# A change to a kernel

A Trainium2 kernel in Tile. Each change is traced through the code before it is run; then its result is given, and at the end why.

## The inputs

From the reference program:

~~~python
D_MODEL = 2048
BATCH = 1
SEQ = 256
DEPTH = 1
DEC_BATCH = 8
DEC_SEQ = 4
PAST_LEN = 2048
PAGE_SIZE = 128
CONV_DIM = D_MODEL // 2
CONV_GROUPS = 8
CONV_WIDTH = 3
SG_DIM = D_MODEL // 2
SG_GROUPS = 8
SG_HEAD = SG_DIM // SG_GROUPS
CHUNK = 128
D_FF = -(-8 * D_MODEL // (3 * 256)) * 256
N_MOD = 6
EPS = 1e-6
IN_SPLITS = (CONV_DIM, CONV_DIM, CONV_DIM, SG_DIM, SG_DIM, D_MODEL, D_MODEL)
IN_COLS = sum(IN_SPLITS)
kernel_name = "hybrid_shortconv_gmlp_decoder_step"
_drawn_inputs = setup_inputs
def setup_inputs(seed: int = 0) -> dict:
    key = jax.random.key(seed)
    ks = jax.random.split(key, 24)
    nrm = lambda k, shape, scale: jax.random.normal(k, shape, jnp.float32) * scale
    L = DEPTH
    return {
        "x_prompt": nrm(ks[0], (BATCH, SEQ, D_MODEL), 1.0),
        "x_sample": nrm(ks[1], (DEC_BATCH, DEC_SEQ, D_MODEL), 1.0),
        "state_conv": nrm(ks[2], (L, DEC_BATCH, CONV_WIDTH - 1, CONV_DIM), 1.0),
        "c_prompt": nrm(ks[3], (BATCH, D_MODEL), 1.0),
        "c_sample": nrm(ks[4], (DEC_BATCH, D_MODEL), 1.0),
        "g_mix": 1.0 + nrm(ks[5], (L, D_MODEL), 0.02),
        "g_ffn": 1.0 + nrm(ks[6], (L, D_MODEL), 0.02),
        "w_ada": nrm(ks[7], (L, D_MODEL, N_MOD * D_MODEL), 0.5 * D_MODEL ** -0.5),
        "b_ada": nrm(ks[8], (L, N_MOD * D_MODEL), 0.02),
        "w_in": nrm(ks[9], (L, D_MODEL, IN_COLS), D_MODEL ** -0.5),
        "w_conv": nrm(ks[10], (L, CONV_WIDTH, CONV_DIM), CONV_WIDTH ** -0.5),
        "g_v": 1.0 + nrm(ks[11], (L, SG_DIM), 0.02),
        "w_sg": nrm(ks[12], (L, SG_GROUPS, CHUNK, CHUNK), CHUNK ** -0.5),
        "b_sg": 1.0 + nrm(ks[13], (L, SG_GROUPS, CHUNK), 0.02),
        "w_pa": nrm(ks[14], (L, CONV_DIM, D_MODEL), CONV_DIM ** -0.5),
        "w_pb": nrm(ks[15], (L, SG_DIM, D_MODEL), SG_DIM ** -0.5),
        "w_out": nrm(ks[16], (L, D_MODEL, D_MODEL), D_MODEL ** -0.5),
        "w_ffn_in": nrm(ks[17], (L, D_MODEL, 2 * D_FF), D_MODEL ** -0.5),
        "w_ffn_out": nrm(ks[18], (L, D_FF, D_MODEL), D_FF ** -0.5),
        "g_final": 1.0 + nrm(ks[19], (D_MODEL,), 0.02),
    }
def setup_inputs(seed=0):
    import zlib
    import numpy as np
    out = dict(_drawn_inputs(seed))
    spreads = {}
    factors = {'g_ffn': 8.0, 'g_v': 7.889, 'b_sg': 24.519, 'g_final': 8.369}
    for name, (base, spread) in spreads.items():
        noise = np.random.default_rng([zlib.crc32(name.encode()), seed]).standard_normal(out[name].shape)
        drawn = base * np.exp(spread * noise) if base else spread * noise
        out[name] = __import__('jax').numpy.asarray(drawn.astype(out[name].dtype))
    for name, factor in factors.items():
        out[name] = (out[name] * factor).astype(out[name].dtype)
    return out
~~~

## The kernel

This version passes the check below. Parts that the changes do not touch are left out, as marked.

~~~python
from contextlib import ExitStack
import numpy as np
import concourse.bass as bass
from concourse import mybir
F32 = mybir.dt.float32
F32R = mybir.dt.float32r
ALU = mybir.AluOpType
AF = mybir.ActivationFunctionType
P = 128
D = 2048
T = 288
TP = 256
TU = T + 10
NB = 8
NS = 4
NC = 9
DFF = 5632
SLOTS = 93
RAW = 5
SEG = 4
SPB = 4
RAWX = 48
LONG = 40
TOK = 12
GK = 0.7978845608028654
GC = 0.044715
EPS = 1e-6
C_BADA, C_GMIX, C_SEL, C_SELK, C1_END = np.cumsum([0, 96, 16, 36, 18]).tolist()
C_GFFN, C_GFIN, C_WCONV, C_STATE, C_ID, C_MASK, C_MASKS, C2_END = np.cumsum(
    [0, 16, 16, 24, 128, 128, 128, 32]
).tolist()
ADA_UNITS = [
    ("aA", (16, 16, 0, 0), 1, 4),
    ("aB", (17, 17, 1, 1), 3, 2),
    ("aC", (20, 22, 4, 6), 2, 2),
    ("aE", (24, 28, 8, 12), 4, 1),
    ("a2", (32, 36, 40, 44), 4, 1),
    ("a3", (48, 52, 56, 60), 4, 1),
    ("a4", (64, 68, 72, 76), 4, 1),
    ("a5", (80, 84, 88, 92), 4, 1),
]
STREAMS = {
    "wA": (0, 1, 8),
    "wB": (1, 3, 4),
    "wC": (1, 7, 2),
    "wE": (4, 4, 4),
    "wD": (8, 8, 2),
# ... lines 48 to 57 left out
def decoder_kernel(tc, d):
    nc = tc.nc
    with ExitStack() as es:
        def pool(name, bufs=1, **kw):
            return es.enter_context(tc.tile_pool(name=name, bufs=bufs, **kw))
        pc = pool("const")
        pw = pool("wstream")
        pslot = pool("slots", SLOTS)
        ptmp = pool("tmp", 5)
        pps = pool("psum", 4, space=bass.MemoryType.PSUM)
        _body(tc, nc, d, pc, pw, pslot, ptmp, pps)
def _body(tc, nc, d, pc, pw, pslot, ptmp, pps):
    ids = [0]
    def nm(s):
        ids[0] += 1
        return f"{s}_{ids[0]}"
    def const(name, shape, dt=F32):
        return pc.tile(shape, dt, tag=name, name=name)
    def slot(dt=F32, shape=(P, T)):
        return pslot.tile(list(shape), dt, tag="s", name=nm("s"), padded_shape=[P, TU])
    def tmp(n=T):
        return ptmp.tile([P, n], F32, tag="t", name=nm("t"), padded_shape=[P, TU])
    def psmain():
        return pps.tile([P, 512], F32, tag="main", name=nm("pm"), bufs=4)
    def psmisc():
        return pps.tile([P, 512], F32, tag="misc", name=nm("px"), bufs=3)
    def behind(i):
        return tc.issue_after(i.ins) if i is not None else ExitStack()
    class Pinned:
        def __init__(self, eng):
            self.eng, self.on, self.last = eng, True, None
        def __getattr__(self, name):
            f = getattr(self.eng, name)
            def call(*args, **kw):
                with behind(self.last):
                    i = f(*args, **kw)
                if self.on:
                    self.last = i
                return i
            return call
    V, A, G, PE, SY = Pinned(nc.vector), Pinned(nc.scalar), nc.gpsimd, nc.tensor, Pinned(nc.sync)
    ct = const("ct", [P, 16, NC])
    cp1 = const("cp1", [P, C1_END])
    cp = const("cp", [P, C2_END])
    bada = cp1[:, C_BADA : C_BADA + 96]
    gmix = cp1[:, C_GMIX : C_GMIX + 16]
    gffn = cp[:, C_GFFN : C_GFFN + 16]
    gfin = cp[:, C_GFIN : C_GFIN + 16]
    wconv = cp[:, C_WCONV : C_WCONV + 24].rearrange("p (m k) -> p m k", k=3)
    state = cp[:, C_STATE : C_STATE + 128].rearrange("p (m b k) -> p m b k", m=8, k=2)
    ident = const("ident", [P, P])
    mask = cp[:, C_MASK : C_MASK + 128]
    masks = const("masks", [P, 32])
    selk = cp1[:, C_SELK : C_SELK + 18]
    x = const("x", [P, 16, T])
    def load_x(a, b):
        SY.dma_start(x[:, a:b, :], d["x"][:, a:b, :])
    def load_consts():
        SY.dma_start(cp, d["cpack2"])
        SY.dma_start(masks[96:], d["cpack2"][:32, C_MASKS : C_MASKS + 32])
    ones = const("ones", [P, P])
    V.memset(ones, 1.0)
    groups = const("groups", [P, 1])
    G.memset(groups, 0.0)
    for j in range(4):
        G.memset(groups[32 * j : 32 * j + 1, :], 1.0)
    mhalf = const("mhalf", [P, 3])
    V.memset(mhalf, -0.5)
    cs = const("cs", [P, 16, 32])
    V.memset(cs, 0.0)
    ctt = const("ctt", [P, 16, NC])
    def silu():
        A.activation(ctt, ct, AF.Tanh, scale=0.5)
        V.scalar_tensor_tensor(ctt, ctt, 1.0, ct, ALU.add, ALU.mult)
        V.tensor_scalar(cs[:, :, :NC], ctt, 0.5, None, ALU.mult)
    mod = const("mod", [P, 96, NC])
    gm1 = const("gm1", [P, 16, NC])
    gm2 = const("gm2", [P, 16, NC])
    zout = const("zout", [P, 8, 18])
    class SquareSum:
        def __init__(self):
            self.acc, self.last = None, None
        def add(self, a):
            q = tmp() if self.last is not None else ptmp.tile([P, T], F32, tag="acc", name=nm("acc"), bufs=1)
            A.activation(q, a, AF.Square)
            if self.last is not None:
                if self.acc is None:
                    self.acc = self.last
                else:
                    V.tensor_tensor(self.acc, self.acc, self.last, ALU.add)
            self.last = q
    TB = (0, 128, T - P)
    def token_rstd3(ss, n, fill=None):
        r = ptmp.tile([P, 3], F32, tag="r", name=nm("r"), bufs=2)
        if fill:
            e = ptmp.tile([P, 3], F32, tag="e", name=nm("e"), bufs=2)
        sums = []
        if not fill:
            V.tensor_tensor(ss.acc, ss.acc, ss.last, ALU.add)
        for a in (ss.acc, ss.last) if fill else (ss.acc,):
            ps = psmisc()
            for c, t0 in enumerate(TB):
                i = chained(PE.matmul, ps[:, c : c + 1], a[:, t0 : t0 + P], ones[:, 0:1], start=True, stop=True)
            sums.append(ps)
            if fill:
                warm(fill[len(sums) - 1], i)
        if fill:
            V.tensor_scalar(e, sums[0][:, :3], 1.0 / n, EPS, ALU.mult, ALU.add)
            V.scalar_tensor_tensor(r, sums[1][:, :3], 1.0 / n, e, ALU.mult, ALU.add)
        else:
            V.tensor_scalar(r, sums[0][:, :3], 1.0 / n, EPS, ALU.mult, ALU.add)
        G.tensor_tensor(r, r, mhalf, ALU.pow)
        return r
    def rstd_bcast(r):
        ps = psmisc()
        for c, t0 in enumerate(TB):
            S["bc"] = PE.matmul(
                ps[:, t0 : t0 + P], r[:, c : c + 1].to_broadcast([P, P]), ident, start=True, stop=True
            )
        return ps[:, :T]
    def sam(ap):
        return ap.rearrange("p (b s) -> p b s", s=NS)
    def bc4(ap):
        return ap.unsqueeze(2).to_broadcast([P, NB, NS])
    def turn(t, n=T):
        return t[:, :n].rearrange("p (a b) -> p b a", a=2)
    def halves(t, n=T):
        return t[:, :n].rearrange("p (a b) -> p a b", a=2)
    def parity(t, n=T):
        return t[:, :n].rearrange("p (b a) -> p a b", a=2)
    def upper(a, n=T):
        hi = slot(F32R, (P, n))
        A.copy(halves(hi, n), parity(a, n))
        return hi
    def lower(a, hi, n=T):
        lo = slot(F32R, (P, n))
        V.tensor_tensor(halves(lo, n), parity(a, n), halves(hi.bitcast(F32), n), ALU.subtract)
        return lo
    def split(a, n=T):
        hi = upper(a, n)
        return hi, lower(a, hi, n)
    def normed(kt, rb):
        t = slot()
        V.tensor_tensor(t, x[:, kt, :], rb, ALU.mult)
        return t
    def in_order(i):
        if S["strict"]:
            S["pe"] = i
        return i
    def chained(op, *args, **kw):
        with behind(S.get("pe")):
            return in_order(op(*args, **kw))
    def warm(n, after=None):
        ps = psmisc()
        with behind(after):
            for _ in range(n):
                PE.matmul(ps[:, :P], ones, ones, start=True, stop=True)
    def scaled(k, gm, columns):
        a = tmp(TU)
        A.activation(a[:, :TP], x[:, k, :TP], AF.Copy, scale=gm[:, k, 0:1])
        G.tensor_tensor(sam(a[:, TP:T]), sam(x[:, k, TP:]), bc4(gm[:, k, 1:]), ALU.mult)
        columns(a[:, T : T + NC])
        G.memset(a[:, T + NC :], 0.0)
        return split(a, TU)
    class Modulate:
        def __init__(self, k, gm, sh0, rb, out):
            self.k, self.gm, self.sh0, self.rb, self.out = k, gm, sh0, rb, out
        def norm(self):
            self.t = normed(self.k, S[self.rb])
        def affine(self):
            k, gm, sh, t = self.k, self.gm, self.sh0 + self.k, self.t
            h = self.h = tmp()
            A.activation(h[:, :TP], t[:, :TP], AF.Identity, bias=mod[:, sh, 0:1], scale=gm[:, k, 0:1])
            G.tensor_tensor(sam(h[:, TP:]), sam(t[:, TP:]), bc4(gm[:, k, 1:]), ALU.mult)
            S["aff"] = G.tensor_tensor(sam(h[:, TP:]), sam(h[:, TP:]), bc4(mod[:, sh, 1:]), ALU.add)
        def high(self):
            self.hi = upper(self.h)
        def low(self):
            self.out[self.k] = (self.hi, lower(self.h, self.hi))
    def modulate(ks, get, gm, sh0, out):
        hs, his = {}, {}
        def affine(k, t):
            h = tmp()
            A.activation(
                h[:, :TP], t[:, :TP], AF.Identity, bias=mod[:, sh0 + k, 0:1], scale=gm[:, k, 0:1]
            )
            G.tensor_tensor(sam(h[:, TP:]), sam(t[:, TP:]), bc4(gm[:, k, 1:]), ALU.mult)
            S["aff"] = G.tensor_tensor(sam(h[:, TP:]), sam(h[:, TP:]), bc4(mod[:, sh0 + k, 1:]), ALU.add)
            hs[k], his[k] = h, upper(h)
        def finish_(k):
            out[k] = (his[k], lower(hs[k], his[k]))
# ... lines 249 to 257 left out
    def residual(m, ps, gt0):
        t = tmp()
        V.tensor_tensor(sam(t[:, TP:]), sam(ps[:, TP:T]), bc4(mod[:, gt0 + m, 1:]), ALU.mult)
        V.scalar_tensor_tensor(x[:, m, :TP], ps[:, :TP], mod[:, gt0 + m, 0:1], x[:, m, :TP], ALU.mult, ALU.add)
        V.tensor_tensor(x[:, m, TP:], t[:, TP:], x[:, m, TP:], ALU.add)
    def gelu2(a):
        q = tmp()
        A.activation(q, a, AF.Square)
        V.tensor_scalar(q, q, GC, 1.0, ALU.mult, ALU.add)
        V.tensor_tensor(q, q, a, ALU.mult)
        A.activation(q, q, AF.Tanh, scale=GK)
        V.scalar_tensor_tensor(a, q, 1.0, a, ALU.add, ALU.mult)
    class Step:
        defer = False
        after, lead = None, 0
        raw = None
        parts = None
    class Ada(Step):
        cur = {}
        apart = False
        def __init__(self, unit, blk):
            self.name, self.fb, self.nq, self.nk = unit
            self.blk = blk
        def load(self):
            self.ks = 2 if self.fb[0] == self.fb[1] else 1
            if self.apart:
                self.raw = [slot(shape=(P, 256)) for _ in range(8)]
                for i, t in enumerate(self.raw):
                    SY.dma_start(t, d[self.name][self.blk][:, 256 * i : 256 * i + 256])
                return
            n = self.nk * 512 * self.nq // self.ks
            self.raw = pw.tile([P, n], F32, tag="raw", name=nm("raw"), bufs=RAW, padded_shape=[P, 2048])
            SY.dma_start(self.raw, d[self.name][self.blk])
        def split(self):
            pass
        def run(self):
            w, ks = self.nq * 128, self.ks
            if self.blk == 0:
                Ada.cur[self.name] = pps.tile([P, 512], F32, tag="ada", name=nm("ada"), bufs=1)
            acc = Ada.cur[self.name]
            for k, h in [(k, h) for k in range(self.nk // ks) for h in range(1 + self.apart)]:
                for j in range(4):
                    kt = self.blk * self.nk + k * ks + j % ks
                    o = (k * 4 + j) * w
                    c = slice(256 * h, 256 * h + 256) if self.apart else slice(0, w)
                    with behind(S.get("pe")):
                        self.last = in_order(
                            PE.matmul(
                                acc[32 * j : 32 * j + 32, c],
                                cs[:, kt, :],
                                self.raw[2 * j + h] if self.apart else self.raw[:, o : o + w],
                                start=(kt < ks),
                                stop=(kt >= 16 - ks),
                                tile_position=(0, 32 * j),
                                skip_group_check=True,
                            )
                        )
            if (self.blk + 1) * self.nk == 16 and not self.defer:
                self.tail()
        def tail(self):
            self.out()
            self.fin()
        def out(self):
            w = self.nq * 128
            self.ev = ptmp.tile([P, 512], F32, tag="ev", name=nm("ev"), bufs=1)
            A.copy(self.ev[:, :w], Ada.cur[self.name][:, :w])
        def fin(self, pe=lambda op, *args, **kw: op(*args, **kw)):
            w, ks, ev = self.nq * 128, self.ks, self.ev
            ps = psmisc()
            if ks == 1:
                for q in range(self.nq):
                    pe(PE.transpose, ps[:, 128 * q : 128 * q + 128], ev[:, 128 * q : 128 * q + 128], ident)
                ng, pv = 4, ps[:, :w].rearrange("p (q j i) -> p q j i", j=4, i=32)[:, :, :, :NC]
            else:
                c = 2 * NC
                for q in range(self.nq):
# ... lines 334 to 343 left out
    class Blk(Step):
        def __init__(self, name, idx, rhs, sink, n=T):
            self.name, self.idx, self.rhs, self.sink, self.n = name, idx, rhs, sink, n
            self.k0, self.nk, self.nm = STREAMS[name]
            n = self.nk * self.nm
            self.per = -(-n // -(-n // SEG))
            self.segs = [(s, min(n, s + self.per)) for s in range(0, n, self.per)]
            self.his, self.parts, self.then = [], [], {}
            self.cuts = self.mate = self.wide = None
            self.apart = False
        def load(self, at=0, n=None):
            size = self.nk * self.nm * 128
            if self.apart:
                self.raw = [slot(shape=(P, 256)) for _ in range(0, size, 256)]
                for i, t in enumerate(self.raw):
                    SY.dma_start(t, d[self.name][self.idx][:, 256 * i : 256 * i + 256])
                return
            if self.mate is not None:
                self.raw = self.mate.both[:, size:]
            elif at == 0:
                self.both = pw.tile([P, self.wide or size], F32, tag="raw", name=nm("raw"), bufs=RAW, padded_shape=[P, 2048])
                self.raw = self.both[:, :size]
            a, b = at * 128, (size if n is None else (at + n) * 128)
            SY.dma_start(self.raw[:, a:b], d[self.name][self.idx][:, a:b])
        def high(self):
            s, e = self.segs[len(self.his)]
            hi = pw.tile([P, (e - s) * 128], F32R, tag="hi", name=nm("hi"), bufs=SPB, padded_shape=[P, SEG * 128])
            for a, b, raw in self.spans(s, e):
                self.cast = A.copy(hi[:, a:b], raw)
            self.his.append(hi)
        def spans(self, s, e):
            if not self.apart:
                return [(0, (e - s) * 128, self.raw[:, s * 128 : e * 128])]
            return [(128 * (i - s), 128 * (i - s) + 256, self.raw[i // 2]) for i in range(s, e, 2)]
        def low(self):
            i = len(self.parts) // self.per
            (s, e), hi = self.segs[i], self.his[i]
            lo = pw.tile([P, (e - s) * 128], F32R, tag="lo", name=nm("lo"), bufs=SPB, padded_shape=[P, SEG * 128])
            for a, b, raw in self.spans(s, e):
                V.tensor_tensor(lo[:, a:b], raw, hi[:, a:b].bitcast(F32), ALU.subtract)
            for i in range(e - s):
                self.parts.append((hi[:, i * 128 : i * 128 + 128], lo[:, i * 128 : i * 128 + 128]))
        def split(self):
            while len(self.his) < len(self.segs):
                self.high()
                self.low()
        def sinks(self, j, ps):
            self.sink(self.idx * self.nm + j, ps)
            for f in self.then.get(j, ()):
                f()
        def run(self):
            cuts = self.cuts or [0, self.nk]
            acc = {}
            for a, b, j in [(a, b, j) for a, b in zip(cuts, cuts[1:]) for j in range(self.nm)]:
                ps = acc[j] if a else acc.setdefault(j, psmain())
                for k in range(a, b):
                    wh, wl = self.parts[j * self.nk + k]
                    ah, al = (turn(t, self.n) for t in self.rhs(self.k0 + k))
                    first, last = k == 0, k == self.nk - 1
                    with behind(S.get("pe")):
                        PE.matmul(ps[:, : self.n], wh, ah, start=first, stop=False)
                    PE.matmul(ps[:, : self.n], wh, al, start=False, stop=False)
                    self.last = in_order(PE.matmul(ps[:, : self.n], wl, ah, start=False, stop=last))
                if b == self.nk:
                    self.sinks(j, ps)
    class FirstBlk(Blk):
        def run(self):
            ah, al = (turn(t, self.n) for t in self.rhs(0))
            cuts = [0] + list(range(2, self.nm + 1))
            for a, b in zip(cuts, cuts[1:]):
                pss = [psmain() for _ in range(a, b)]
                for n in range(3):
                    for i, ps in enumerate(pss):
                        wh, wl = self.parts[a + i]
                        w, r = ((wh, ah), (wl, ah), (wh, al))[n]
                        with behind(S.get("pe")):
                            self.last = in_order(
                                PE.matmul(ps[:, : self.n], w, r, start=n == 0, stop=n == 2)
                            )
                for i, ps in enumerate(pss):
                    self.sinks(a + i, ps)
    class KBlk(Blk):
        def run(self):
            if self.idx == 0:
                S["kps"] = [psmain() if j else psmisc() for j in range(self.nm)]
            nb = 16 // self.nk
            for k in range(self.nk):
                ah, al = (turn(t, TU) for t in self.rhs(self.idx * self.nk + k))
                first, last = self.idx + k == 0, self.idx == nb - 1 and k == self.nk - 1
                for j in range(self.nm):
                    ps = S["kps"][j]
                    wh, wl = self.parts[k * self.nm + j]
                    PE.matmul(ps[:, :TU], wh, ah, start=first, stop=False)
                    PE.matmul(ps[:, :TU], wh, al, start=False, stop=False)
                    self.last = PE.matmul(ps[:, :TU], wl, ah, start=False, stop=last)
                    for f in self.then.get((k, j), ()):
                        f()
            if self.idx == nb - 1:
                for j, ps in enumerate(S.pop("kps")):
                    self.sink(j, ps)
    class Do(Step):
        def __init__(self, f):
            self.f = f
        def load(self):
            pass
        split = load
        def run(self):
            self.f()
    units = {u[0]: u for u in ADA_UNITS}
    def ada(name):
        u = units[name]
        return [Ada(u, b) for b in range(16 // u[3])]
    S = {"strict": True}
    def square(k, eng):
        q = sq[k] = slot()
        if eng is A:
            A.activation(q, x[:, k, :], AF.Square)
        else:
            G.tensor_tensor(q, x[:, k, :], x[:, k, :], ALU.mult)
    def sums1():
        ps = S["sq"] = psmisc()
        with behind(S["pe"]):
            for k in range(16):
                j = k % 4
# ... lines 468 to 477 left out
    def sums1_out():
        q = S["sqo"] = tmp()
        A.copy(q, S["sq"][:, :T])
    def rstd1():
        q = S["sqo"]
        r = S["r1"] = ptmp.tile([P, 3], F32, tag="r", name=nm("r"), bufs=2)
        ps = psmisc()
        with behind(S["pe"]):
            for c, t0 in enumerate(TB):
                i = PE.matmul(ps[:, c : c + 1], q[:, t0 : t0 + P], groups, start=True, stop=True)
        in_order(i)
        V.tensor_scalar(r, ps[:, :3], 1.0 / D, EPS, ALU.mult, ALU.add)
        G.tensor_tensor(r, r, mhalf, ALU.pow)
    def norm1():
        with behind(S["pe"]):
            ps = rstd_bcast(S["r1"])
        in_order(S["bc"])
        S["rb1"] = ptmp.tile([P, T], F32, tag="rb", name=nm("rb"), bufs=1)
        A.copy(S["rb1"], ps)
    def early0():
        a = S["x0"] = tmp(TU)
        G.memset(a[:, T + NC :], 0.0)
        gain1(0, 1)
        V.tensor_scalar(a[:, :TP], x[:, 0, :TP], gm1[:, 0, 0:1], None, ALU.mult)
        V.tensor_tensor(sam(a[:, TP:T]), sam(x[:, 0, TP:]), bc4(gm1[:, 0, 1:]), ALU.mult)
        G.tensor_copy(a[:, T : T + NC], mod[:, 0, :])
        G.tensor_tensor(
            a[:, T + 1 : T + NC], a[:, T + 1 : T + NC], a[:, T : T + 1].to_broadcast([P, NB]), ALU.subtract
        )
        wA[0].high()
        hi = upper(a, TU)
        wA[0].low()
        xe[0] = (hi, lower(a, hi, TU))
        wA[0].high()
        wA[0].low()
    def later():
        S["rbl"] = ptmp.tile([P, T], F32, tag="acc", name=nm("acc"), bufs=1)
        with behind(wB[2].cast):
            A.copy(S["rbl"], S["rb1"])
    def rescale(m0, m1, rb="rb1"):
        def f():
            for m in range(m0, m1):
                a = part[m]
                with behind(S["aff"]):
                    G.tensor_tensor(a[:, :T], a[:, :T], S[rb], ALU.mult)
                G.tensor_tensor(sam(a[:, TP:T]), sam(a[:, TP:T]), bc4(a[:, T + 1 : T + NC]), ALU.add)
        return Do(f)
    xe, sq = {}, {}
    h1 = {}
    def gain1(k0, k1):
        V.scalar_tensor_tensor(
            gm1[:, k0:k1, :],
            mod[:, 16 + k0 : 16 + k1, :],
            1.0,
            gmix[:, k0:k1].unsqueeze(2).to_broadcast([P, k1 - k0, NC]),
            ALU.add,
            ALU.mult,
        )
    ahead = {}
    def norms_ahead(k0, k1):
        return Do(lambda: ahead.update({k: normed(k, S["rb1"]) for k in range(k0, k1)}))
    def mk_h1(k0, k1):
        return Do(lambda: modulate(range(k0, k1), lambda k: ahead.pop(k) if k in ahead else normed(k, S["rb1"]), gm1, 0, h1))
    part = {}
    def sinkA(m, ps):
        n = TU if m < RAWX else T
        part[m] = slot(shape=(P, n))
        if m % 2:
            A.copy(part[m], ps[:, :n])
        else:
            V.tensor_copy(part[m], ps[:, :n])
    def sinkB(m, ps):
        a = part[m]
        if m < RAWX:
            V.scalar_tensor_tensor(a[:, :T], ps[:, :T], a[:, T : T + 1], a[:, :T], ALU.add, ALU.add)
            part[m] = a[:, :T]
        else:
            sinkC(m, ps)
    def sinkC(m, ps):
        V.tensor_tensor(part[m], ps[:, :T], part[m], ALU.add)
    ya, yb, u2 = {}, {}, {}
    vn, wsg = {}, {}
    def sinkD(m, ps):
        a = part[m]
        V.tensor_tensor(a, ps[:, :T], a, ALU.add)
        if 32 <= m < 40:
# ... lines 564 to 574 left out
    def mix_conv(j):
        b, c, hc = part.pop(j), part.pop(8 + j), part.pop(16 + j)
        z = tmp()
        V.tensor_tensor(z, c, hc, ALU.mult)
        V.tensor_copy(zout[:, j, 0:2], z[:, TP - 2 : TP])
        V.tensor_copy(zout[:, j, 2:].rearrange("p (b k) -> p b k", k=2), sam(z[:, TP:])[:, :, 2:])
        zs = ptmp.tile([P, NB, 6], F32, tag="zs", name=nm("zs"), bufs=2)
# ... lines 582 to 584 left out
        w = [wconv[:, j, k : k + 1] for k in range(3)]
        V.tensor_scalar(o[:, :TP], z[:, :TP], w[2], None, ALU.mult)
        V.scalar_tensor_tensor(o[:, 1:TP], z[:, : TP - 1], w[1], o[:, 1:TP], ALU.mult, ALU.add)
        V.scalar_tensor_tensor(o[:, 2:TP], z[:, : TP - 2], w[0], o[:, 2:TP], ALU.mult, ALU.add)
        os = sam(o[:, TP:])
        V.tensor_scalar(os, zs[:, :, 2:], w[2], None, ALU.mult)
        V.scalar_tensor_tensor(os, zs[:, :, 1:5], w[1], os, ALU.mult, ALU.add)
        V.scalar_tensor_tensor(os, zs[:, :, 0:4], w[0], os, ALU.mult, ALU.add)
# ... lines 593 to 596 left out
    def v_stats():
        r = S["rv"] = token_rstd3(S["accv"], 4096)
        V.tensor_scalar(r, r, 0.5, None, ALU.mult)
        S["gv"] = []
        for i in range(4):
            t = slot(shape=(P, 256))
            SY.dma_start(t, d["gv"][:, 256 * i : 256 * i + 256])
            S["gv"].append(t)
    def v_transpose(i):
        def f():
            rv = S["rv"]
            for tb, t0 in enumerate(TB):
                ps = psmisc()
                for q in range(2):
                    a = part[32 + 2 * i + q]
                    chained(PE.transpose, ps[:, 128 * q : 128 * q + 128], a[:, t0 : t0 + P], ident)
                t = slot(shape=(P, 256))
                s = slice(0, P)
                if tb == 2:
                    G.memset(t, 0.0)
                    s = slice(96, P)
                V.scalar_tensor_tensor(t[s], ps[s, :256], rv[s, tb : tb + 1], S["gv"][i][s], ALU.mult, ALU.mult)
                vn[tb, i] = t
                if tb == 1:
                    G.dma_start(d["o_vp"][:, 256 * i : 256 * i + 256], t)
                if tb == 2:
                    G.dma_start(d["o_vs"][:, 256 * i : 256 * i + 256], t[96:])
            for k in (32 + 2 * i, 33 + 2 * i):
                part.pop(k)
        return f
    def sg_load():
        for i in range(4):
            t = slot(shape=(P, 256))
            SY.dma_start(t, d["wsg"][:, 256 * i : 256 * i + 256])
            tv = t.rearrange("p (g t) -> p g t", g=2)
            G.tensor_tensor(tv, tv, mask.unsqueeze(1).to_broadcast([P, 2, P]), ALU.mult)
# ... lines 633 to 642 left out
        def f():
            w, b = wsg.pop(i)
            pss = []
            for q in range(2):
                ps = psmisc()
                sl = slice(128 * q, 128 * q + 128)
                chained(PE.matmul, ps[:, 0:128], vn[0, i][:, sl], w[:, q, :], start=True, stop=True)
                chained(PE.matmul, ps[:, 128:256], vn[1, i][:, sl], w[:, q, :], start=True, stop=True)
                chained(PE.matmul, ps[:, 256:288], vn[2, i][:, sl], wsg["s"][:, 2 * i + q, :], start=True, stop=True)
                pss.append(ps)
            for q, ps in enumerate(pss):
                gate(2 * i + q, q, b, ps)
            for tb in range(3):
                vn.pop((tb, i))
# ... lines 657 to 671 left out
    m1, mg = {}, {}
    def sink_pa(m, ps):
        a = part.pop(40 + m)
        V.scalar_tensor_tensor(a, a, 1.0, ps[:, :T], ALU.add, ALU.mult)
        m1[m] = a
    def sink_pb(m, ps):
        b = part.pop(56 + m)
        V.scalar_tensor_tensor(b, b, 1.0, ps[:, :T], ALU.add, ALU.mult)
        a = m1.pop(m)
        V.tensor_tensor(a, a, b, ALU.add)
        mg[m] = split(a)
    def half_gt():
        V.tensor_scalar(mod[:, 32:48, :], mod[:, 32:48, :], 0.5, None, ALU.mult)
    def sink_wo(m, ps):
        residual(m, ps, 32)
        if m == 0:
            S["acc2"] = SquareSum()
        S["acc2"].add(x[:, m, :])
        if m == 8:
            V.scalar_tensor_tensor(
                gm2, mod[:, 64:80, :], 1.0, gffn.unsqueeze(2).to_broadcast([P, 16, NC]), ALU.add, ALU.mult
            )
        for k in range(2 * m - 16, 2 * m - 14) if m >= 8 else ():
            xg[k] = scaled(k, gm2, lambda t: G.tensor_copy(t, mod[:, 48 + k, :]))
    h2, xg = {}, {}
    def rstd2():
        S["pe"] = fk[0].last
        S["r2"] = token_rstd3(S["acc2"], D)
        S["pe"] = None
    def norm2():
        with behind(fk[0].last):
            ps = rstd_bcast(S["r2"])
        S["rb2"] = ptmp.tile([P, T], F32, tag="rb", name=nm("rb"), bufs=1)
        A.copy(S["rb2"], ps)
    def mk_h2(k0, k1):
        def f():
            modulate(range(k0, k1), lambda k: normed(k, S["rb2"]), gm2, 48, h2)
        return Do(f)
    act = {}
    def sink_fi(i, ps):
        f, up = i // 2, i % 2
        if not up:
            S["gate"] = ps
            return
        pg = S.pop("gate")
        t = tmp()
        A.activation(t, pg[:, :T], AF.Tanh, scale=0.5)
        V.scalar_tensor_tensor(t, t, 1.0, pg[:, :T], ALU.add, ALU.mult)
        V.scalar_tensor_tensor(t, t, 0.5, ps[:, :T], ALU.mult, ALU.mult)
        act[f] = split(t)
    def sink_fk(i, ps):
        w = ptmp.tile([P, NC], F32, tag="w9", name=nm("w9"), bufs=2)
        A.copy(w, ps[:, T : T + NC])
        t = slot()
        V.tensor_tensor(t, ps[:, :T], S["rb2"], ALU.mult)
        V.tensor_scalar(t[:, :TP], t[:, :TP], w[:, 0:1], None, ALU.add)
        V.tensor_tensor(sam(t[:, TP:]), sam(t[:, TP:]), bc4(w[:, 1:]), ALU.add)
        sink_fi(i, t)
    def sink_fo(q):
        def f(m, ps):
            residual(m, ps, 80)
            if q == 3:
                if m == 0:
                    S["acc3"] = SquareSum()
                S["acc3"].add(x[:, m, :])
                A.activation(x[:, m, :], x[:, m, :], AF.Copy, scale=gfin[:, m : m + 1])
        return f
    def finish():
        ss, n = S["acc3"], TOK
        r = ptmp.tile([P, 3], F32, tag="r", name=nm("r"), bufs=2)
        e = ptmp.tile([P, 3], F32, tag="e", name=nm("e"), bufs=2)
        ps = psmisc()
        def sums(a, o):
            for c, t0 in enumerate(TB):
                chained(PE.matmul, ps[:, o + c : o + c + 1], a[:, t0 : t0 + P], ones[:, 0:1], start=True, stop=True)
        def bank(g, t):
            if g < 2:
                return psmain()
            return psmisc() if t else pps.tile([P, 512], F32, tag="ada", name=nm("ada"), bufs=1)
        banks = {}
        def turns(jobs):
            for q, t in jobs:
                if q % 4 == 0:
                    banks[q // 4, t] = bank(q // 4, t)
                pt = banks[q // 4, t]
                chained(PE.transpose, pt[:, 128 * (q % 4) : 128 * (q % 4) + 128], x[:, q, 128 * t : 128 * t + 128], ident)
# ... lines 758 to 766 left out
        px = psmisc()
        for c, t0 in enumerate(TB):
            chained(PE.matmul, px[:, t0 : t0 + P], r[:, c : c + 1].to_broadcast([P, P]), ident, start=True, stop=True)
        rb = px[:, :T]
        outs = [pw.tile([P, 2048], F32, tag="raw", name=nm("raw"), bufs=RAW, padded_shape=[P, 2048]) for _ in range(2)]
        def place(g, t, a=0, b=512):
            o = 512 * (2 * g + t)
            return outs[o // 2048][:, o % 2048 + a : o % 2048 + b]
        def by_act(g, t, a=0, b=512):
            A.activation(place(g, t, a, b), banks[g, t][:, a:b], AF.Copy, scale=r[:, t : t + 1])
        def by_dve(g, t, a=0, b=512):
            V.tensor_scalar(place(g, t, a, b), banks[g, t][:, a:b], r[:, t : t + 1], None, ALU.mult)
        def store(g0, g1, a=0, b=512):
            w = outs[g0 // 2][:, 1024 * (g0 % 2) : 1024 * (g0 % 2) + 1024 * (g1 - g0)]
            SY.dma_start(
                d["o_t"][:, 2 * g0 : 2 * g1, a:b], w.rearrange("p (c f) -> p c f", f=512)[:, :, a:b]
            )
        def feature_rows(i, j):
            v = x[:, i:j, :]
            V.tensor_tensor(v, v, rb.unsqueeze(1).to_broadcast([P, j - i, T]), ALU.mult)
            SY.dma_start(d["o_y"][:, i - n : j - n, :], v)
        def samples():
            o = outs[1][:, 1024 : 1024 + 32 * n]
            V.tensor_tensor(
                o.rearrange("p (m s) -> p m s", m=n),
                x[:, :n, TP:],
                rb[:, TP:].unsqueeze(1).to_broadcast([P, n, T - TP]),
                ALU.mult,
            )
            SY.dma_start(d["o_s"], o)
        for h in (0, 256):
            by_act(0, 0, h, h + 256)
# ... lines 799 to 808 left out
        feature_rows(14, 16)
    def visits(unit, m, *after):
        return [unit[i : i + m] for i in range(0, len(unit) - m, m)] + [unit[len(unit) - m :] + list(after)]
    def weave(main, side, a, b):
        out, n = [], len(side)
        done = 0
        for i, s in enumerate(main):
            out.append(s)
            want = n if i >= b else max(0, (i - a + 1) * n // (b - a + 1))
            for v in side[done:want]:
                out += v
            done = max(done, want)
        return out
    rh1 = h1.__getitem__
    aA, aB, aC, aE = (ada(n) for n in ("aA", "aB", "aC", "aE"))
    wA = [FirstBlk("wA", 0, xe.__getitem__, sinkA, TU)]
    wA += [Blk("wA", i, xe.__getitem__, sinkA, TU) for i in range(1, RAWX // 8)]
    wA += [Blk("wA", i, rh1, sinkA) for i in range(RAWX // 8, 9)]
    wB = [Blk("wB", i, rh1, sinkB) for i in [*range(RAWX // 4, 18), *range(LONG // 4, RAWX // 4)]]
    wC = [Blk("wC", i, rh1, sinkB) for i in range(LONG // 2)]
    wB[0].cuts, wC[0].cuts = [0, 1, 2, 3], [0, 3, 7]
    wE = [Blk("wE", i, rh1, sinkC) for i in range(LONG // 4, 18)]
    for i in range(1, 7, 2):
        wA[i].wide, wA[i + 1].mate = 2048, wA[i]
    wA[7].apart = wA[8].apart = True
    mo = [Modulate(k, gm1, 0, "rb1", h1) for k in range(16)]
    def at(blk, **acts):
        for j, f in acts.items():
            blk.then.setdefault(int(j[1:]), []).extend(f)
    for b, c in zip(wA, wA[1:]):
        at(b, j1=[c.high], j2=[c.low], j5=[c.high], j6=[c.low])
        c.defer = True
    at(wA[8], j1=[wB[0].high], j2=[wB[0].low], j4=[wB[0].high], j5=[wB[0].low], j6=[wB[0].high], j7=[wB[0].low])
    wA[0].defer = wB[0].defer = True
    def squares(*ks):
        return [lambda k=k, e=(G if k in (6, 7, 8, 9, 10, 12, 14, 15) else A): square(k, e) for k in ks]
    at(wA[0], j3=squares(0), j7=squares(1))
    at(wA[1], j3=squares(2), j7=squares(4))
    at(wA[2], j3=squares(3, 6, 7, 8), j7=squares(5, 9, 10))
    at(wA[3], j3=squares(11, 12, 14, 15), j7=squares(13))
    at(wA[4], j0=[sums1_out], j2=[rstd1])
    at(wA[5], j0=[mo[0].norm], j2=[mo[0].affine], j4=[mo[0].high], j6=[mo[0].low])
    at(wA[7], j0=[aB[-1].tail], j3=[lambda: gain1(1, 4)], j4=[mo[1].affine], j6=[mo[1].high])
    at(wA[8], j0=[mo[1].low], j1=[mo[2].affine], j4=[mo[2].high], j6=[mo[2].low])
    at(wB[5], j0=[aC[-1].tail])
    for u in (aA, aB, aC):
        u[-1].defer = True
    def gain(k0, k1):
        return Do(lambda: gain1(k0, k1))
    def free():
        mo[3].affine()
        mo[3].high()
        mo[3].low()
        V.on = A.on = False
    def norms():
        for k in range(1, 4):
            mo[k].norm()
    steps = [Do(silu), Do(lambda: warm(10)), *aA[:2], Do(lambda: warm(1, aA[1].last)), aA[2]]
    steps += [Do(lambda: warm(2, aA[2].last)), aA[3], Do(lambda: warm(1, aA[3].last)), Do(aA[3].tail), Do(early0)]
    steps += [Do(lambda: warm(5, aA[3].last))] + wA[:4] + aB[:2] + [Do(sums1), wA[4]] + aB[2:4] + [Do(norm1), wA[5]]
    steps += aB[4:6] + [wA[6], Do(norms)] + aB[6:] + wA[7:] + [Do(free), *wB[:2]]
    steps += aC[:2] + [wB[2], Do(later), norms_ahead(4, 8), rescale(LONG, RAWX, "rbl")] + aC[2:4] + wB[3:4] + aC[4:6] + wB[4:5] + aC[6:] + [wB[5], gain(4, 8)]
    steps += [mk_h1(4, 5), wB[6], mk_h1(5, 6), mk_h1(6, 7), wB[7], mk_h1(7, 8), rescale(0, LONG)]
    steps += weave(wC, visits(aE, 4, gain(8, 16)), 2, 15)[:-4]
    steps += [wC[16], wC[17], mk_h1(8, 9), wC[18], mk_h1(9, 10), wC[19], mk_h1(10, 11)]
    for i in range(8):
        steps += [wE[i]] + ([mk_h1(11 + i, 12 + i)] if i < 5 else [])
    steps.append(Do(lambda: [setattr(e, a, None) for e in (V, A, SY) for a in ("on", "last")]))
    def wD(m0, m1):
        return [Blk("wD", i, rh1, sinkD) for i in range(m0 // 2, m1 // 2)]
    d0 = wD(32, 40)
    d0[0].cuts = [0, 6, 8]
    d0 += wD(24, 32)
    for j in range(0, 8, 2):
        d0 += wD(j, j + 2) + wD(8 + j, 10 + j) + wD(16 + j, 18 + j)
    d0 += wD(40, 72)
    d0 += [Blk("pa", i, ya.__getitem__, sink_pa) for i in range(8)]
    d0 += [Blk("pb", i, yb.__getitem__, sink_pb) for i in range(8)]
    wo = [Blk("wo", i, mg.__getitem__, sink_wo) for i in range(16)]
    a2, a3, a4 = ada("a2"), ada("a3"), ada("a4")
    def late(unit):
        unit[-1].tail = unit[-1].out
        return [Do(lambda: unit[-1].fin(chained))]
    def eight(blks):
        for b in blks[1:5]:
            b.apart = True
        return blks
    beside = {20: [Do(sg_load)]}
    for i, v in enumerate(visits(a2, 4) + visits(a3, 4)):
        beside[5 * i + 2] = v
    beside[42], beside[47], beside[57] = [], eight(a4[:8]), eight(a4[8:])
    for i in range(4):
        beside[5 * i + 7].append(Do(v_transpose(i)))
        beside[5 * i + 27].append(Do(spatial(i)))
    beside[7][:0] = [Do(v_stats)]
    beside[22][:0] = late(a2) + [Do(half_gt)]
    beside[42][:0] = late(a3)
    for i, s in enumerate(d0 + wo):
        if s is wo[0]:
            steps.append(Do(lambda: S.update(strict=False, pe=None)))
        steps += [s] + beside.pop(i, [])
    def ffin(q):
        fi = [Blk("fi", i - 4, h2.__getitem__, lambda j, ps: sink_fi(j + 4, ps)) for i in range(max(4, 22 * q), 22 * q + 22)]
        return fi
    def ffout(q):
        return [Blk(f"f{q}", i, act.__getitem__, sink_fo(q)) for i in range(16)]
    fk = [KBlk("fk", i, xg.__getitem__, sink_fk) for i in range(4)]
    fk[0].defer = fk[1].defer = True
    fk[0].then = {(1, 1): [rstd2], (2, 2): [norm2]}
    steps += [Do(fk[0].split), fk[0], Do(lambda: fk[1].split()), mk_h2(0, 6), fk[1], mk_h2(6, 11), fk[2], mk_h2(11, 16), fk[3]]
    a5 = ada("a5")
    steps += weave(ffin(0), [eight(a5[:8]), eight(a5[8:])], 0, 17)
    for q in range(3):
        nxt = ffin(q + 1)
        steps += nxt[:2] + ffout(q) + nxt[2:]
    steps += ffout(3) + [Do(finish)]
    AHEAD = RAW
    n = len(steps)
    stream = [s for s in steps if not isinstance(s, Do)]
    pos = {id(s): i for i, s in enumerate(stream)}
    loads, held = [], []
    order = list(stream)
    for s in [s for s in stream if isinstance(s, Ada) and s.apart]:
        i = order.index(s)
        order.remove(s)
        order.insert(i - 6 + s.blk % 8, s)
    for s in order:
        if isinstance(s, Ada) and s not in aA and not s.apart:
            held.append(s)
        else:
            loads.append(s)
            loads += held
            held = []
    aA[0].load()
    SY.dma_start(ct, d["c"])
    for s in aA[1:]:
        s.load()
    SY.dma_start(cp1, d["cpack1"])
    wA[0].load(0, SEG)
    load_x(0, 1)
    wA[0].load(SEG)
    pieces = {wA[1]: (1, 6), wA[2]: (6, 11), wA[3]: (11, 16)}
    blks = [s for s in stream if isinstance(s, Blk)]
    nxt, cur = 0, 0
    for s in steps:
        if isinstance(s, Do):
            s.run()
            continue
        i = pos[id(s)]
        if i + AHEAD < len(stream):
            nx = loads[i + AHEAD]
            nx.load()
            if nx in pieces:
                load_x(*pieces[nx])
            if nx is wA[3]:
                SY.dma_start(ident, d["cpack2"][:, C_ID : C_ID + P])
            if nx is wC[1]:
                load_consts()
        while (
            nxt < len(blks)
            and blks[nxt].raw is not None
            and nxt <= cur + 1
            and not (blks[nxt].defer and blks[nxt] is not s)
        ):
            blks[nxt].split()
# ... lines 974 to 977 left out
def _pack(w, k0, nk, nmt):
    c = w.shape[1]
    b = w[k0 * P : (k0 + nk) * P].reshape(nk, P, c // (nmt * P), nmt, P)
    return np.ascontiguousarray(b.transpose(2, 1, 3, 0, 4)).reshape(c // (nmt * P), P, nmt * nk * P)
def _feat(v):
    return np.ascontiguousarray(v.reshape(-1, P).T)
def kernel(**inputs):
    import concourse.bacc as _bacc
    import concourse.tile as _tile
    from concourse.bass_utils import run_bass_kernel_spmd as _run
    a = {k: np.asarray(v) for k, v in inputs.items()}
# ... lines 989 to 994 left out
    tt = np.arange(P)
    mask = (tt[:, None] <= tt[None, :]).astype(np.float32)
    r = np.arange(32)
    masks = np.zeros((P, 32), np.float32)
    masks[:32] = (r[:, None] // NS == r[None, :] // NS) & (r[:, None] <= r[None, :])
    sel = np.zeros((P, 36), np.float32)
    selk = np.zeros((P, 18), np.float32)
# ... lines 1002 to 1019 left out
    )
    arr["gv"] = np.ascontiguousarray(np.broadcast_to(a["g_v"][0][None], (P, 1024)))
    arr["bsg"] = np.ascontiguousarray(np.broadcast_to(a["b_sg"][0].reshape(1, 1024), (P, 1024)))
    arr["wsg"] = np.ascontiguousarray(wsg.transpose(2, 0, 1)).reshape(P, 1024)
    ws4 = wsg[:, :NS, :NS].transpose(2, 0, 1)
    arr["wsgs"] = np.ascontiguousarray(np.tile(ws4, (NB, 1, NB))).reshape(32, 256)
    wada = a["w_ada"][0]
    for name, fb, nq, nk in ADA_UNITS:
        w = nq * P
        cols = [wada[:, f * P : f * P + w].reshape(16, P, w) for f in fb]
        if fb[0] == fb[1]:
            s = np.stack([c[j % 2 :: 2] for j, c in enumerate(cols)], 2)
            nk //= 2
        else:
            s = np.stack(cols, 2)
        nb = s.shape[0] // nk
        s = s.reshape(nb, nk, P, 4 * w).transpose(0, 2, 1, 3)
        arr[name] = np.ascontiguousarray(s).reshape(nb, P, nk * 4 * w)
    src = {
        "wA": a["w_in"][0],
        "wB": a["w_in"][0],
        "wC": a["w_in"][0],
        "wE": a["w_in"][0],
        "wD": a["w_in"][0],
# ... lines 1044 to 1060 left out
    for k, v in arr.items():
        d[k] = nc.dram_tensor(f"in_{k}", v.shape, mybir.dt.from_np(v.dtype), kind="ExternalInput").ap()
    for k, s in outs.items():
        d[k] = nc.dram_tensor(k, s, F32, kind="ExternalOutput").ap()
# ... lines 1065 to 1082 left out
~~~

## The check

Each version is built for the chip and then run in the instruction-level simulator with its race detector on. The run must end, and the outputs must be finite and agree with the reference within bounds. A version can fail by a data race, a semaphore race, a deadlock, NaN or inf, wrong values, a read of memory that it has not written, or a refusal by the build. The simulator fills memory that was never written with NaN and refuses most reads of bytes that still belong to an earlier tile. Tile gives a tile its slot at its first write; tiles of one tag take their slots in the order in which the code first writes them, while other ready work may be reordered; a deadlock over slots is found when the kernel is built.

## Change 1, to the kernel above

~~~diff
--- before.py
+++ after.py
@@ -15,7 +15,7 @@
 NS = 4
 NC = 9
 DFF = 5632
-SLOTS = 93
+SLOTS = 91
 RAW = 5
 SEG = 4
 SPB = 4
@@ -125,11 +125,14 @@
     V.memset(mhalf, -0.5)
     cs = const("cs", [P, 16, 32])
     V.memset(cs, 0.0)
+    csr = const("csr", [P, 16, 32], F32R)
+    V.memset(csr.bitcast(F32), 0.0)
     ctt = const("ctt", [P, 16, NC])
     def silu():
         A.activation(ctt, ct, AF.Tanh, scale=0.5)
         V.scalar_tensor_tensor(ctt, ctt, 1.0, ct, ALU.add, ALU.mult)
         V.tensor_scalar(cs[:, :, :NC], ctt, 0.5, None, ALU.mult)
+        V.tensor_scalar(csr[:, :, :], cs, 0.5, None, ALU.mult)
     mod = const("mod", [P, 96, NC])
     gm1 = const("gm1", [P, 16, NC])
     gm2 = const("gm2", [P, 16, NC])
@@ -301,11 +304,16 @@
                     o = (k * 4 + j) * w
                     c = slice(256 * h, 256 * h + 256) if self.apart else slice(0, w)
                     with behind(S.get("pe")):
+                        w_ = self.raw[2 * j + h] if self.apart else self.raw[:, o : o + w]
+                        r_ = self.name == "a2"
+                        if r_:
+                            w_ = pw.tile([P, 512], F32R, tag="hi", name=nm("hi"), bufs=SPB, padded_shape=[P, SEG * 128])
+                            A.copy(w_, self.raw[:, o : o + w])
                         self.last = in_order(
                             PE.matmul(
                                 acc[32 * j : 32 * j + 32, c],
-                                cs[:, kt, :],
-                                self.raw[2 * j + h] if self.apart else self.raw[:, o : o + w],
+                                cs[:, kt, :] if not r_ else csr[:, kt, :],
+                                w_,
                                 start=(kt < ks),
                                 stop=(kt >= 16 - ks),
                                 tile_position=(0, 32 * j),
@@ -365,11 +373,13 @@
                 self.raw = self.both[:, :size]
             a, b = at * 128, (size if n is None else (at + n) * 128)
             SY.dma_start(self.raw[:, a:b], d[self.name][self.idx][:, a:b])
-        def high(self):
+        def high_pool(self):
+            self.high(G.tensor_copy)
+        def high(self, copy=A.copy):
             s, e = self.segs[len(self.his)]
             hi = pw.tile([P, (e - s) * 128], F32R, tag="hi", name=nm("hi"), bufs=SPB, padded_shape=[P, SEG * 128])
             for a, b, raw in self.spans(s, e):
-                self.cast = A.copy(hi[:, a:b], raw)
+                self.cast = copy(hi[:, a:b], raw)
             self.his.append(hi)
         def spans(self, s, e):
             if not self.apart:
@@ -514,8 +524,12 @@
         S["rbl"] = ptmp.tile([P, T], F32, tag="acc", name=nm("acc"), bufs=1)
         with behind(wB[2].cast):
             A.copy(S["rbl"], S["rb1"])
-    def rescale(m0, m1, rb="rb1"):
+    tick = const("tick", [P, 1])
+    def rescale(m0, m1, rb="rb1", pace=None):
         def f():
+            if pace is not None:
+                with behind(S["aff"]):
+                    S["aff"] = G.tensor_copy(tick, part[pace][:, 0:1])
             for m in range(m0, m1):
                 a = part[m]
                 with behind(S["aff"]):
@@ -836,9 +850,11 @@
         for j, f in acts.items():
             blk.then.setdefault(int(j[1:]), []).extend(f)
     for b, c in zip(wA, wA[1:]):
-        at(b, j1=[c.high], j2=[c.low], j5=[c.high], j6=[c.low])
+        first = c.high_pool if c is wA[8] else c.high
+        second = c.high_pool if c in wA[6:] else c.high
+        at(b, j1=[first], j2=[c.low], j5=[second], j6=[c.low])
         c.defer = True
-    at(wA[8], j1=[wB[0].high], j2=[wB[0].low], j4=[wB[0].high], j5=[wB[0].low], j6=[wB[0].high], j7=[wB[0].low])
+    at(wA[8], j1=[wB[0].high_pool], j2=[wB[0].low], j4=[wB[0].high], j5=[wB[0].low], j6=[wB[0].high_pool], j7=[wB[0].low])
     wA[0].defer = wB[0].defer = True
     def squares(*ks):
         return [lambda k=k, e=(G if k in (6, 7, 8, 9, 10, 12, 14, 15) else A): square(k, e) for k in ks]
@@ -867,9 +883,11 @@
     steps += [Do(lambda: warm(2, aA[2].last)), aA[3], Do(lambda: warm(1, aA[3].last)), Do(aA[3].tail), Do(early0)]
     steps += [Do(lambda: warm(5, aA[3].last))] + wA[:4] + aB[:2] + [Do(sums1), wA[4]] + aB[2:4] + [Do(norm1), wA[5]]
     steps += aB[4:6] + [wA[6], Do(norms)] + aB[6:] + wA[7:] + [Do(free), *wB[:2]]
-    steps += aC[:2] + [wB[2], Do(later), norms_ahead(4, 8), rescale(LONG, RAWX, "rbl")] + aC[2:4] + wB[3:4] + aC[4:6] + wB[4:5] + aC[6:] + [wB[5], gain(4, 8)]
-    steps += [mk_h1(4, 5), wB[6], mk_h1(5, 6), mk_h1(6, 7), wB[7], mk_h1(7, 8), rescale(0, LONG)]
-    steps += weave(wC, visits(aE, 4, gain(8, 16)), 2, 15)[:-4]
+    steps += aC[:2] + [wB[2], Do(later), rescale(LONG, RAWX, "rbl")] + aC[2:4] + wB[3:4] + [norms_ahead(4, 8)] + aC[4:6] + wB[4:5] + aC[6:] + [wB[5], gain(4, 8)]
+    steps += [mk_h1(4, 5), wB[6], mk_h1(5, 6), mk_h1(6, 7), wB[7], mk_h1(7, 8), rescale(0, 2, pace=RAWX - 5), rescale(2, 4, pace=RAWX - 3)]
+    paced = [[b] + ([rescale(2 * i + 4, 2 * i + 6, pace=2 * i)] if 2 * i + 6 <= LONG else []) for i, b in enumerate(wC)]
+    for v in weave(paced, [[u] for u in visits(aE, 4, gain(8, 16))], 2, 15)[:-4]:
+        steps += v
     steps += [wC[16], wC[17], mk_h1(8, 9), wC[18], mk_h1(9, 10), wC[19], mk_h1(10, 11)]
     for i in range(8):
         steps += [wE[i]] + ([mk_h1(11 + i, 12 + i)] if i < 5 else [])
@@ -939,9 +957,8 @@
             loads.append(s)
             loads += held
             held = []
-    aA[0].load()
-    SY.dma_start(ct, d["c"])
-    for s in aA[1:]:
+    A.dma_start(ct, d["c"])
+    for s in aA:
         s.load()
     SY.dma_start(cp1, d["cpack1"])
     wA[0].load(0, SEG)
~~~

### Trace

1. The diff, hunk by hunk.
   - `SLOTS` goes from 93 to 91 in tag "s".
   - New const `csr` [128, 16, 32] F32R is memset, then filled in `silu` from `cs`.
   - `Ada.run`, for "a2" only, takes a [128, 512] F32R tile in tag "hi" per matmul, fills it with `A.copy`, and multiplies by `csr`.
   - `Blk.high` takes a copy function, and `high_pool` uses GpSimd.
   - `rescale` gains `pace`, which copies one column into the new const `tick`.
   - Some high casts around wA and wB[0] go to GpSimd.
   - `norms_ahead(4, 8)` moves after wB[3]. `rescale(0, LONG)` is cut into pairs attached to wC blocks.
   - The load of `ct` moves to the ScalarE queue, ahead of all aA loads.

2. Space. `csr` adds 16*32*4 = 2048 bytes per partition and `tick` a padded word. Two slots fewer give back at least 2*298*4 = 2384 bytes. Growth is negligible.

3. Value of `csr`. `ctt` = (tanh(c/2)+1)*c, which is 2*silu(c). `cs` = 0.5*ctt = silu(c). The new line `V.tensor_scalar(csr[:, :, :], cs, 0.5, None, ALU.mult)` halves once more, so `csr` = 0.5*silu(c). Does anything remove the half? "a2" covers mod 32 to 47, and `half_gt` is still run after `late(a2)`, multiplying by 0.5 as before. Nothing printed compensates, although part of `fin` is left out. The product part of the mixer's gate would be half of what it should be. Every element of `csr` is written before "a2" reads it.

4. Operands of the "a2" matmul. The unit has nq = 4, ks = 1 and nk = 1, so w = 512 and k = 0. Each block makes four tiles, j = 0 to 3, each [128, 512], equal to `SEG * 128`. Both operands are F32R. The output is acc[32j : 32j+32, 0:512], one bank, at column tile 32j. The Trainium skill's PSUM page says float32r matmuls force the full column group in the instruction, while the zero region follows the written quadrants. Whether the builder accepts a float32r column tile cannot be settled from that, so a refusal stays possible.

5. Slots of tag "hi". The tag has `bufs=SPB` = 4. Who else holds it where "a2" runs? `beside[2]`, `[7]`, `[12]`, `[17]` hold four "a2" blocks each, beside wD blocks. For wD, nk = 8 and nm = 2, so n = 16, per = 4, and segs are (0,4), (4,8), (8,12), (12,16). One wD block therefore needs four "hi" tiles, the whole tag.

6. Code order at the first visit. The driver's `while` splits blocks as long as `nxt <= cur + 1`, raw is loaded and the block is not deferred or is the current step. The lines that advance `cur` are left out. With `cur` naming the current block, d0[3] is split before d0[2] runs. If `cur` advances on completion, the loop reached at step a2[0] can split d0[4] too. Both readings have d0[3].split() before a2[0].run(). With AHEAD = 5, d0[3] has been loaded, and wD blocks are not deferred.

7. First writes of "hi" are therefore d0[2] hi 0..3, d0[3] hi 0..3, then a2[0]'s tile for j = 0. The d0[2] tiles free as its matmuls finish, and d0[3] takes the same four slots. The a2 tile for j = 0 then needs a d0[3] tile to be released.

8. When is d0[3] hi 0 released? After its last reader, a matmul in d0[3].run(). That run is emitted after the a2 visit, and each weight's first matmul there is under `with behind(S.get("pe"))`. Is the chain active? `S["strict"]` starts True and becomes False only at wo[0], far later. `in_order` stores each a2 matmul in `S["pe"]`, so the first matmul of d0[3] is held behind the last matmul of a2[3]. That matmul follows a2[0]'s first one, which reads the tile filled by `A.copy(w_, ...)`.

9. The ring: copy into the a2 tile waits for the release of d0[3] hi 0; that release waits for d0[3] matmuls; those wait for the a2 matmuls by the issue edge; those wait for the copy. Could the scheduler give the a2 tile a slot before d0[3]'s? First writes of one tag follow code order, so no. Splitting d0[4] as well would only lengthen the queue in front. The old code had no such ring, since a2 read `self.raw` from tag "raw" directly.

10. The wC weave. `paced` attaches `rescale(2i+4, 2i+6)` while 2i+6 <= 40, i.e. i = 0 to 17. The first two calls cover parts 0..3; i = 0 covers 4, 5; i = 15 covers 34, 35; i = 16 and 17 cover 36..39. The side visits are all placed by main index 15, so `[:-4]` drops paced[16] to paced[19]. The next line adds bare `wC[16], wC[17]`. Parts 36 to 39 are thus never multiplied by `rb1` nor given their shift differences, although sinkB adds to them. That is a second wrong value.

11. Pace reads. `part[43]` and `part[45]` exist from sinkA, and `part[2*i]` is read after wC[i]'s sink. `tick` is written by GpSimd only and never read. Each pair attached to wC[0] to wC[15] is rescaled before the wC block two places later uses it. This closes.

12. GpSimd casts. `high_pool` reads SBUF raw and writes SBUF F32R, so no PSUM operand appears. `later` uses `wB[2].cast`, still from the default `A.copy`, so its issue edge stays on ScalarE. The `ct` load has its own tile, and `silu` depends on it through tracked accesses.

13. Ranking. Steps 3 and 10 give wrong values if the kernel runs. The ring of steps 7 to 9 is met earlier, when slots are allotted at build, and holds on every schedule. A builder refusal of the float32r column tile would come sooner but is unsupported by a stated rule. The forecast is a deadlock over the four "hi" slots.

Verdict before the run: it deadlocks (chance of passing: 2 in 100).

### Result

The version deadlocked.

~~~text
DeadlockException: Deadlock detected!
Tile zs_1028_5019 (needed by I-5020, InstTensorCopy from kernel.py::93) is waiting for a slot of tag 'zs' of pool 'tmp' (bufs=2); all of that tag's slots are held by zs_959_4697, zs_965_4742.
Tile s_899_4433 (needed by I-4434, InstDMACopy from kernel.py::93) is waiting for a slot of tag 's' of pool 'slots' (bufs=91); all of that tag's slots are held by s_101_414, s_104_422, s_107_430, s_113_444, s_115_450, s_118_458, s_121_466, s_128_505, s_131_513, s_134_521, s_139_536, s_141_542, s_143_548, s_146_556, s_149_564, s_159_596, s_162_604, s_165_612, s_169_624, s_171_630, s_174_638, s_177_646, s_181_656, s_189_682, s_191_688, s_194_697, s_197_706, s_199_712, s_201_718, s_204_727, s_207_736, s_215_762, s_219_776, s_222_785, s_225_794, s_227_801, s_230_811, s_233_820, s_237_831, s_240_83 [cut]
Tile raw_820_3976 (needed by I-3977, InstDMACopy from kernel.py::93) is waiting for a slot of tag 'raw' of pool 'wstream' (bufs=5); all of that tag's slots are held by raw_748_3609, raw_761_3683, raw_776_3769, raw_791_3857, raw_806_3945.
Tile hi_807_3947 (needed by I-3948, InstTensorCopy from kernel.py::93) is waiting for a slot of tag 'hi' of pool 'wstream' (bufs=4); all of that tag's slots are held by hi_792_3859, hi_794_3863, hi_796_3867, hi_798_3871.
If the tiles on a line above must be live at the same time, raise bufs= for their tag or give some of them another tag.
  line 1082, in kernel: with _tile.TileContext(nc) as tc:
~~~

## Trying a fix

Steps 6 to 9 found the ring: hi_792 to hi_798 are d0[3]'s, and hi_807 opens d0[4]'s split, ahead of a2[0]'s tiles. The casts need another tag. Steps 3 and 10 name faults to mend too; SLOTS = 91 likely starves the last v_transpose.

~~~diff
--- before.py
+++ after.py
@@ -16,5 +16,5 @@
 NC = 9
 DFF = 5632
-SLOTS = 91
+SLOTS = 93
 RAW = 5
 SEG = 4
@@ -126,6 +126,4 @@
     cs = const("cs", [P, 16, 32])
     V.memset(cs, 0.0)
-    csr = const("csr", [P, 16, 32], F32R)
-    V.memset(csr.bitcast(F32), 0.0)
     ctt = const("ctt", [P, 16, NC])
     def silu():
@@ -133,5 +131,4 @@
         V.scalar_tensor_tensor(ctt, ctt, 1.0, ct, ALU.add, ALU.mult)
         V.tensor_scalar(cs[:, :, :NC], ctt, 0.5, None, ALU.mult)
-        V.tensor_scalar(csr[:, :, :], cs, 0.5, None, ALU.mult)
     mod = const("mod", [P, 96, NC])
     gm1 = const("gm1", [P, 16, NC])
@@ -299,4 +296,7 @@
                 Ada.cur[self.name] = pps.tile([P, 512], F32, tag="ada", name=nm("ada"), bufs=1)
             acc = Ada.cur[self.name]
+            if self.name == "a2":
+                csr = ptmp.tile([P, 32], F32R, tag="rb", name=nm("rb"), bufs=1)
+                V.tensor_copy(csr, cs[:, self.blk, :])
             for k, h in [(k, h) for k in range(self.nk // ks) for h in range(1 + self.apart)]:
                 for j in range(4):
@@ -308,10 +308,10 @@
                         r_ = self.name == "a2"
                         if r_:
-                            w_ = pw.tile([P, 512], F32R, tag="hi", name=nm("hi"), bufs=SPB, padded_shape=[P, SEG * 128])
+                            w_ = ptmp.tile([P, 512], F32R, tag="ev", name=nm("ev"), bufs=1)
                             A.copy(w_, self.raw[:, o : o + w])
                         self.last = in_order(
                             PE.matmul(
                                 acc[32 * j : 32 * j + 32, c],
-                                cs[:, kt, :] if not r_ else csr[:, kt, :],
+                                cs[:, kt, :] if not r_ else csr,
                                 w_,
                                 start=(kt < ks),
@@ -525,5 +525,5 @@
         with behind(wB[2].cast):
             A.copy(S["rbl"], S["rb1"])
-    tick = const("tick", [P, 1])
+    tick = ctt[:, 0, 0:1]
     def rescale(m0, m1, rb="rb1", pace=None):
         def f():
@@ -889,5 +889,5 @@
     for v in weave(paced, [[u] for u in visits(aE, 4, gain(8, 16))], 2, 15)[:-4]:
         steps += v
-    steps += [wC[16], wC[17], mk_h1(8, 9), wC[18], mk_h1(9, 10), wC[19], mk_h1(10, 11)]
+    steps += [*paced[16], *paced[17], mk_h1(8, 9), wC[18], mk_h1(9, 10), wC[19], mk_h1(10, 11)]
     for i in range(8):
         steps += [wE[i]] + ([mk_h1(11 + i, 12 + i)] if i < 5 else [])
~~~

Tags "ev" and "rb" are idle during "a2": each cast frees its slot after its own matmuls, with no wait on d0[3]. Both fit existing slots and tick reuses ctt, so 93 slots need no space beyond the passing kernel's. Factors and parts 36 to 39 are restored. What remains is a build refusal of float32r at column tiles 32, 64 and 96, or its single-pass rounding exceeding the bounds. Those two risks are real; a pass is slightly likelier. Chance of passing: 60 in 100.

The patched version was refused by the build.

~~~text
DOES NOT COMPILE: (Matmult: I-3977)Source Kernel "kernel:"File "kernel.py",line 313 [INTERNAL_ERROR] [NCC_IXCG864] ISA check failed
 6# 0x00005625AB64F59B in bin/walrus_driver
[cut]
~~~

### A second try, on top of the first

The deadlock is gone; step 4's possible refusal, which it hid, now shows. Recounting instruction numbers from the first message, with the first patch's changes, likely makes I-3977 the first "a2" block's j = 1 matmul, the first at a column tile other than 0. That block's j = 0 matmul has the same dtypes and 512 columns but starts at column 0. The float32r operands of change 1 set this off: the PSUM page of the Trainium skill says that float32r forces the full column group, which does not fit `tile_position=(0, 32 * j)`. A repair can keep F32R and write the full array from column 0. A stationary of 128 columns, with the 32 of `cs` at column 32j and zeros elsewhere, puts each product in its old partitions and adds zero to the others. One start must then cover the whole bank.

~~~diff
--- before.py
+++ after.py
@@ -297,6 +297,7 @@
             acc = Ada.cur[self.name]
             if self.name == "a2":
-                csr = ptmp.tile([P, 32], F32R, tag="rb", name=nm("rb"), bufs=1)
-                V.tensor_copy(csr, cs[:, self.blk, :])
+                csr = ptmp.tile([P, 224], F32R, tag="rb", name=nm("rb"), bufs=1)
+                V.tensor_copy(csr, cs[:, self.blk, 31:32].to_broadcast([P, 224]))
+                V.tensor_copy(csr[:, 96:128], cs[:, self.blk, :])
             for k, h in [(k, h) for k in range(self.nk // ks) for h in range(1 + self.apart)]:
                 for j in range(4):
@@ -312,11 +313,11 @@
                         self.last = in_order(
                             PE.matmul(
-                                acc[32 * j : 32 * j + 32, c],
-                                cs[:, kt, :] if not r_ else csr,
+                                acc[:, c] if r_ else acc[32 * j : 32 * j + 32, c],
+                                cs[:, kt, :] if not r_ else csr[:, 96 - 32 * j : 224 - 32 * j],
                                 w_,
-                                start=(kt < ks),
-                                stop=(kt >= 16 - ks),
-                                tile_position=(0, 32 * j),
+                                start=(kt < ks and (j == 0 or not r_)),
+                                stop=(kt >= 16 - ks and (j == 3 or not r_)),
                                 skip_group_check=True,
+                                **({} if r_ else {"tile_position": (0, 32 * j)}),
                             )
                         )
~~~

The matmuls take the full-array form that Blk already uses with F32R. The slices 96 - 32j to 224 - 32j stay within 224 columns, and 896 bytes fit the "rb" slot of 1152. Column 31 of `cs` is zero from its memset. One start at block 0, j = 0 clears the bank, and all later products accumulate. The remaining risk is the single-pass rounding of the "a2" gate against bounds that are not printed. Chance of passing: 74 in 100.

The patched version passed the check.

The run confirms that the patch cures both build faults and keeps "a2" in F32R; the patched version was not run on a chip. It gives up the four column tiles, the cut to 91 slots, and the four-slot rotation of the casts, since "ev" has one slot. The first try's starvation at 91 slots guessed at left-out lines, and no run shows whether 91 slots would deadlock without the "hi" ring. `SLOTS = 93`, the factor and the two rescales were not tested alone.

## Why change 1 failed

The deadlock turns on a rule given under the check: tiles of one tag are first written in code order, so no reordering lets "a2" pass the blocks already split. Before the change, "a2" read `self.raw` from tag "raw" and took no "hi" tile, so d0[3] could run and free its slots.

The second fault is a refusal by the build, reached only once slots can be allotted. The Trainium skill's PSUM page says that float32r matmuls force the full column group in the instruction. The message names one refused "a2" matmul, by the recount likely j = 1, and says nothing of the one at column tile 0. The last run shows that the full-array form is accepted. The message gives only a failed ISA check, so that the forced column group is the reason stays an inference. It fits that Blk's F32R matmuls, with 128-column stationaries, and the old "a2", with column tiles in plain F32, were both accepted.

On a chip. The build stops while the instructions are being ordered, so no program exists and nothing reaches a chip.

The trace in hindsight. The forecast was right. Steps 5, 6, 8 and 9 decided it: full "hi" tag, order edge through `S["pe"]`, copy waiting behind.

Step 7 is false in "then a2[0]'s tile for j = 0": d0[4]'s four "hi" tiles come between, so a2's first tile needs one of d0[4]'s released, and waits for d0[3]'s only through that. Step 6 had left this open because the `cur` lines are left out; the names in the message settle it, and the ring only gets longer.

Step 4's doubt was justified: the build refused an "a2" matmul once the deadlock was gone. Step 13 is false in "A builder refusal of the float32r column tile would come sooner": the deadlock came first, while instructions were being ordered, and the refusal came in code generation.

Step 3's halved `csr` rests on a partly left-out `fin`, and step 10's unscaled parts 36 to 39 stand in the code. The patched version removes the extra half and restores both rescales.

To carry over. When an edit takes tiles from a tag that a prefetched block already fills (here four of four "hi" slots), check whether the block holding them is ordered, by an issue edge such as `S["pe"]`, behind the consumer of the new tiles. When it also changes a matmul's dtype to F32R, check the column tile separately: a deadlock can hide a refusal.
